# A change to a kernel

A Trainium2 kernel in raw Bass. Each change is traced through the code before it is run; then its result is given, and at the end why.

## The inputs

From the reference program:

~~~python
D_MODEL = 1024
BATCH = 1
SEQ = 1024
DEPTH = 1
CTX_LEN = 256
GRID_W = 64
D_MIX = D_MODEL
W_A = D_MIX // 4
W_B = D_MIX // 4
W_C = D_MIX // 4
W_D = D_MIX - W_A - W_B - W_C
MLSTM_HEADS = 4
MLSTM_HD = W_A // MLSTM_HEADS
MLSTM_CHUNK = 64
SGU_GROUPS = 4
SGU_GD = W_B // SGU_GROUPS
SGU_CHUNK = 128
CONV_WIDTH = 31
CONV_PAD = CONV_WIDTH // 2
S5_P = 16
S5_GROUPS = W_D // S5_P
S5_N = 64
D_FF = -(-8 * D_MODEL // (3 * 256)) * 256
ALPHA = (2 * DEPTH) ** 0.25
BETA = (8 * DEPTH) ** -0.25
LN_EPS = 1e-5
OFF_B = 4 * W_A + 4 * MLSTM_HEADS
OFF_C = OFF_B + 2 * W_B
OFF_D = OFF_C + 2 * W_C
P_IN = OFF_D + W_D
_first_inputs = first_inputs
_narrow_inputs = first_inputs
CHUNK = 64
Q_BLOCK = 128
PLE_DIM = 256
EPS = 1e-6
ROPE_THETA = 500000.0
RET_HEADS = 8
RET_DK = 64
RET_DV = 64
RET_THETA = 10000.0
RET_W = RET_HEADS * RET_DV
DSA_HEADS = 8
DSA_HEAD_DIM = 64
DSA_ROPE = DSA_HEAD_DIM // 4
DSA_NOPE = DSA_HEAD_DIM - DSA_ROPE
DSA_LATENT = 128
DSA_VDIM = 64
TOPK_MAX = 256
def setup_inputs(seed=0):
    out = dict(first_inputs(seed))
    for name, value in second_inputs(seed + 1).items():
        if name != "x":
            out[name + "_2"] = value
    return out
def setup_inputs(seed=0):
    import zlib
    import numpy as np
    out = dict(_drawn_inputs(seed))
    spreads = {}
    factors = {'s5_glu_b': 8.0,
     'norm_mix_2': 7.404,
     'ret_norm_2': 8.0,
     'kv_norm_2': 8.0,
     'w_uk_2': 5.832,
     'norm_ple_2': 64.0,
     'p_2': 3.643,
     'w_ple_gate_2': 5.474,
     'w_ple_proj_2': 3.646}
    for name, (base, spread) in spreads.items():
        noise = np.random.default_rng([zlib.crc32(name.encode()), seed]).standard_normal(out[name].shape)
        drawn = base * np.exp(spread * noise) if base else spread * noise
        out[name] = jnp.asarray(drawn.astype(out[name].dtype))
    for name, factor in factors.items():
        out[name] = (out[name] * factor).astype(out[name].dtype)
    return out
~~~

## The kernel

This version passes the check below. Parts that the changes do not touch are left out, as marked.

~~~python
import math
import numpy as np
import concourse.bass as bass
from concourse import mybir
F32 = mybir.dt.float32
I32 = mybir.dt.int32
FR = mybir.dt.float32r
ALU = mybir.AluOpType
ACT = mybir.ActivationFunctionType
AX = mybir.AxisListType
P = 128
T = 1024
# ... lines 13 to 15 left out
NT = T // P
# ... lines 17 to 22 left out
DFF = 2816
NF = DFF // P
# ... lines 25 to 79 left out
        self.nc, self.I, self.out = nc, I, out
# ... lines 81 to 164 left out
    nc, I = K.nc, K.I
# ... lines 166 to 180 left out
    S = K.s5S = {n: K.sem("s5p_" + n) for n in "in cin bin ldtx part sinin sinout rot chain bychain pchain".split()}
# ... lines 182 to 307 left out
        mm = K.nc.tensor.matmul(bank[32 * j:32 * j + 2, :], K.ones[r, 0:2], K.brow[g][r, :], start=first, stop=False)
# ... lines 309 to 311 left out
        mm = K.nc.tensor.matmul(bank[32 * j:32 * j + 2, :], K.cols[:, :, t], w[:, j * HALF:(j + 1) * HALF],
                                start=first, stop=(t == KT - 1))
# ... lines 314 to 430 left out
    nc, I = K.nc, K.I
# ... lines 432 to 437 left out
    S = K.s5S
# ... lines 439 to 446 left out
    mm, ev = K.sem("s5_mm"), K.sem("s5_ev")
# ... lines 448 to 714 left out
def stage_mixers(K):
    nc, I = K.nc, K.I
# ... lines 717 to 785 left out
    names = ("prm rows mm ev qp sor xr hadd readout centred squared rooted cons apr gcp ycp sel conv ctmm sgn wst bmm bdone ycn yc_tr yc_ev yb_tr yb_ev "
             "g1 g2 g3 gx gmm ga gb colmm colev st lfr away pr qn ptr smm pvmm nr ker umm hr yam yae eps1 eps2 chain pchain").split()
    S = {n: K.sem("mx_" + n) for n in names}
# ... lines 789 to 800 left out
    with nc.Block() as block:
# ... lines 802 to 906 left out
        def _(pe):
# ... lines 908 to 994 left out
            def update(n):
                step, d = steps[n]
                if step == NL - 1:
                    return
                pe.wait_ge(S["ker"], n + 1)
                if n >= 4:
                    pe.wait_ge(S["st"], n - 1)
                for h in range(HEADS):
                    o = (h // 2) * HX
                    last = nc.tensor.matmul(grown(n)[(h % 2) * HD:(h % 2 + 1) * HD, o:o + HX], ke[n % 4][:, h, :], vx[:, order[d][step], h, :],
                                            start=True, stop=True)
                last.then_inc(S["umm"], 1)
# ... lines 1007 to 1018 left out
            for m in range(2 * NCT):
                update(m)
# ... lines 1021 to 1028 left out
            for n in range(2 * NCT, len(steps)):
                update(n)
# ... lines 1031 to 1048 left out
            def turn_rows(half):
                pe.wait_ge(S["hr"], half + 1)
# ... lines 1051 to 1187 left out
        def _(dve):
# ... lines 1189 to 1367 left out
            for half in range(2):
# ... lines 1369 to 1373 left out
                v.tensor_tensor(wide, wide, so[:, t, :], ALU.mult).then_inc(S["hr"], 1)
def join_programs(K):
    nc, I = K.nc, K.I
# ... lines 1377 to 1389 left out
    mm, mev, sq, x1r, hr, tr, thi, chain = (K.sem("jn_" + n) for n in "mm mev sq x1r hr tr thi chain".split())
# ... lines 1391 to 1423 left out
    def turn(pe, i):
        pe.wait_ge(hr, i + 1)
# ... lines 1426 to 1508 left out
    def vector(dve, first_rows, early, during):
# ... lines 1510 to 1517 left out
        for i in range(NT):
# ... lines 1519 to 1542 left out
            v.tensor_tensor(h[i % 4][:], h[i % 4][:], K.MOD[:, 3 * D:4 * D], ALU.add).then_inc(hr, 1)
    J = Kept(nc, I, None)
    J.sync, J.gpsimd, J.tensor, J.scalar, J.vector = sync, gpsimd, tensor, scalar, vector
    J.mm, J.mev, J.x1r, J.hr, J.stored, J.thi, J.turn, J.take = mm, mev, x1r, hr, stored, thi, turn, take
# ... lines 1547 to 1565 left out
LEAD = 4
BLOCK = {1: 0, 2: 1, 6: 2, 5: 3, 7: 4, 4: 5, 3: 6}
PAIRED = (6, 5, 7, 4, 3)
IN_UNITS = [(p, f) for p in (1, 2) for f in range(LEAD)]
IN_UNITS += [(p, f + s) for f in range(0, LEAD, 2) for p in PAIRED for s in range(2)]
IN_UNITS += [(p, LEAD) for p in (1, 2, 6, 5, 7)]
for _f in range(LEAD, NF - 2):
    IN_UNITS += [(1, _f + 1), (4, _f), (2, _f + 1), (3, _f), (6, _f + 1), (5, _f + 1), (7, _f + 1)]
IN_UNITS += [(1, NF - 1), (4, NF - 2), (2, NF - 1), (6, NF - 1), (5, NF - 1), (7, NF - 1), (3, NF - 2), (4, NF - 1), (3, NF - 1)]
OUT_UNITS = [(g, f) for g in range(3) for f in range(NF)]
KEPT = 2
def stage_join_ffn(K):
    nc, I = K.nc, K.I
    KH = KT // 2
    J = join_programs(K)
    NI = len(IN_UNITS)
    NU = NI + len(OUT_UNITS)
    NS = NF - KEPT
    at_unit = {x: u for u, x in enumerate(IN_UNITS)}
    main_kb = (((20, 22), (0, 2), (116, 124), (118, 126), (120, 128), (122, 130), (8, 10)),
               ((104, 106), (108, 110), (48, 56), (50, 58), (52, 60), (54, 62), (12, 14)))
    lead_kb = (main_kb[0][0:2], main_kb[1][0:2], ((112, 114), (4, 6)), ((64, 66), (68, 70)))
    def block_tiles(name, raw_kb, hi_kb, raw=None):
        return (K.at(f"ff_{name}r", raw_kb, [P, KH, P]) if raw is None else raw, K.at(f"ff_{name}h", hi_kb, [P, KH, P], FR), K.at(f"ff_{name}l", raw_kb, [P, KH, P], FR))
    pair_raw = [K.at(f"ff_w{s}p", main_kb[s][4][0], [P, 2, KH, P]) for s in range(2)]
    main = [[block_tiles(f"w{s}{j}", *kb, pair_raw[s][:, j - 4] if j in (4, 5) else None) for j, kb in enumerate(main_kb[s])] for s in range(2)]
    lead = [[block_tiles(f"e{f}{j}", *kb) for j, kb in enumerate(lead_kb[f])] for f in range(LEAD)]
    row_kb = {1: (164, 172), 2: (180, 188), 6: (32, 24), 5: (40, 132), 7: (80, 148), 4: (88, 140), 3: (96, 156)}
    row_high = {p: K.at(f"ff_rh{p}", h, [P, KH, HALF], FR) for p, (h, l) in row_kb.items()}
    row_low = {p: K.at(f"ff_rl{p}", l, [P, KH, HALF], FR) for p, (h, l) in row_kb.items()}
    row_raw = {1: K.XT[:, 0, 0:KH], 2: K.XT[:, 0, KH:], 5: K.XT[:, 0, 0:KH], 4: K.XT[:, 0, KH:], 7: K.XT[:, 1, 0:KH], 3: K.XT[:, 1, KH:],
               6: K.at("ff_r6", row_kb[6][1], [P, KH, HALF])}
    first = [K.at(f"ff_c{s}", kb, [P, HALF]) for s, kb in enumerate((76, 78, 196))] + [K.wsT[:].rearrange("p a b -> p (a b)")]
    second = [K.at(f"ff_d{s}", kb, [P, HALF]) for s, kb in enumerate((16, 72))]
    third = [K.at(f"ff_u{s}", kb, [P, HALF]) for s, kb in enumerate((18, 74))]
    def place(half, f):
        if half:
            return second[f % 2]
        return first[f if f < LEAD else f % 2]
    hid_kb = (((180, 182), (104, 106)), ((184, 186), (112, 114)), ((20, 22), (188, 190)), ((172, 174), (192, 194)), ((176, 178), (108, 110)),
              ((24, 26), (28, 30)), ((32, 34), (36, 38)), ((132, 134), (40, 42)), ((136, 138), (44, 46)), ((148, 150), (152, 154)),
              ((80, 82), (84, 86)), ((116, 118), (120, 122)), ((124, 126), (128, 130)), ((140, 142), (88, 90)), ((144, 146), (92, 94)),
              ((96, 98), (100, 102)), ((156, 158), (160, 162)), ((48, 50), (52, 54)), ((56, 58), (60, 62)), ((12, 14), (18, 74)),
              ((76, 64), (16, 66)), ((78, 68), (72, 70)))
    hid_raw = [[K.at(f"ff_hr{f}{t}", kb[0], [P, HALF]) for t, kb in enumerate(of)] for f, of in enumerate(hid_kb[0:NS])]
    hid_raw += [[place(t, f) for t in range(2)] for f in range(NS, NF)]
    hid_low = [[K.at(f"ff_hl{f}{t}", kb[0], [P, HALF], FR) for t, kb in enumerate(of)] for f, of in enumerate(hid_kb)]
    hid_high = [[K.at(f"ff_hh{f}{t}", kb[1], [P, HALF], FR) for t, kb in enumerate(of)] for f, of in enumerate(hid_kb)]
    slot_kb = ((4, 6), (0, 2), (164, 166), (168, 170), (8, 10), (24, 26), (32, 34))
    out_slots = [(K.at(f"ff_o{s}r", r, [P, HALF]), K.at(f"ff_o{s}h", h, [P, HALF], FR), K.at(f"ff_o{s}l", r, [P, HALF], FR))
                 for s, (r, h) in enumerate(slot_kb)]
    cycles = ((0, 1, 2, 3, 4), (4, 0, 1), (5, 6, 0, 1, 4))
    slot_of = [cycles[g][f % len(cycles[g])] for g, f in OUT_UNITS]
    def last_user(q):
        return max((r for r in range(q) if slot_of[r] == slot_of[q]), default=-1)
    def use_of(q):
        return sum(slot_of[r] == slot_of[q] for r in range(q + 1))
    K.ynT = K.at("ynT", 164, [P, 2, KT, HALF])
    g2 = K.g2
    lead_in = [[K.sem(f"ff_lin{f}{j}") for j in range(2)] for f in range(LEAD)]
    main_in = [[K.sem(f"ff_min{s}{j}") for j in range(3)] for s in range(2)]
    out_in = [n for pair in lead_in for n in pair][0:len(slot_kb)]
    NB = 4
    back_in = [K.sem(f"ff_bin{s}") for s in range(NB)]
    sm, sm4, hi, lo, mm, xs, xhi, xlo, s1, c11, cu2, cu3, c22, c12, sl0, sl1, hd0, hd1 = (
        K.sem("ff_" + n) for n in "sm sm4 hi lo mm xs xhi xlo s1 c11 cu2 cu3 c22 c12 sl0 sl1 hd0 hd1".split())
    lhi, llo, bhi, blo, om, oh, oea, oed = (K.sem("ff_" + n) for n in "lhi llo bhi blo om oh oea oed".split())
    kept_st = [[K.sem(f"ff_kst{t}{s}") for s in range(2)] for t in range(2)]
    lead_st = [K.sem(f"ff_lst{s}") for s in range(2)]
    K.x2 = nc.dram_tensor("x2", (T, D), F32, kind="Internal").ap()
    hid = nc.dram_tensor("ff_hid", (NS, 2, P, HALF), F32, kind="Internal").ap()
    K.fe_x = [K.at(f"fe_x{s}", kb, [P, D]) for s, kb in enumerate((144, 20, 88))]
    E = {n: K.sem("ff_e" + n) for n in "back x sq x2 ss h chain".split()}
    stored, K.fe_y_in = [K.sem(f"ff_st{s}") for s in range(2)], [K.sem(f"ff_yin{s}") for s in range(2)]
    st, mv, rs, ss = K.prm[:, 0:12].rearrange("p (a b) -> p a b", a=2), K.prm[:, 12:14], K.prm[:, 14:15], K.prm[:, 16:20]
    K.fe_rows = K.at("fe_rows", 132, [P, 3, D])
    K.fe_x_in, K.fe_rows_in = [K.sem(f"fe_xin{s}") for s in range(3)], K.sem("fe_rin")
    w1 = I["w_ffn_in"][0].rearrange("(h k p) (a f) -> p h k a f", p=P, h=2, a=2)
    w2 = I["w_ffn_out"][0].rearrange("(f p) n -> f p n", p=P)
    def rows_of(i):
        return K.ynT[:, 0, :, i * P:(i + 1) * P]
# ... lines 1647 to 1657 stand in the diff
            return
        if half == 0 and f < 2 * LEAD - 2 and f >= LEAD:
# ... lines 1660 to 1665 stand in the diff
        @block.sync
        def _(sp):
            J.sync(sp)
            def lead_load(f, j):
                sp.dma_start(lead[f][j][0][:], w1[:, j, :, 0, f * P:(f + 1) * P]).then_inc(lead_in[f][j], 16)
            def main_load(f, j):
                sp.dma_start(main[f % 2][j][0][:], w1[:, j, :, 0, f * P:(f + 1) * P]).then_inc(main_in[f % 2][j], 16)
            def pair_load(f):
                for h in range(2):
                    sp.dma_start(pair_raw[f % 2][:, h], w1[:, h, :, 1, f * P:(f + 1) * P]).then_inc(main_in[f % 2][2], 16)
            def out_load(q):
                g, f = OUT_UNITS[q]
                if last_user(q) >= 0:
                    sp.wait_ge(om, last_user(q) + 1)
                elif g == 2:
                    sp.wait_ge(om, NF + 5 + f + 1)
                n = slice(0, HALF) if g == 0 else slice(HALF, D)
                sp.dma_start(out_slots[slot_of[q]][0][:], w2[f][:, n]).then_inc(out_in[slot_of[q]], 16)
            def back_load(f):
                if f >= NB:
                    sp.wait_ge(back_in[f % NB], 32 * (f // NB))
                for t in range(2):
                    if t == 0 and 2 <= f < LEAD:
                        sp.wait_ge(lead_st[f - 2], 16)
                    else:
                        sp.wait_ge(kept_st[t][f % 2], 16 * stores(t, f))
                    sp.dma_start(hid_raw[f][t][:], hid[f, t]).then_inc(back_in[f % NB], 16)
            lead_load(0, 0)
            sp.wait_ge(J.x1r, NT - 1)
            lead_load(1, 0)
            lead_load(2, 0)
            sp.wait_ge(J.mm, NT)
            lead_load(3, 0)
            lead_load(0, 1)
            lead_load(2, 1)
            lead_load(3, 1)
            sp.wait_ge(J.x1r, NT)
            lead_load(1, 1)
            pair_load(0)
            sp.wait_ge(J.thi, 12)
            pair_load(1)
            for j in range(2):
                for f in range(2):
                    sp.wait_ge(mm, at_unit[1 + j, f] + 1)
                    main_load(f, j)
            for f in range(2, NF):
                for j in range(2):
                    if f - 2 < LEAD:
                        sp.wait_ge((sm, sm4)[j], (3 * (f - 2) + 3, f - 1)[j])
                    else:
                        sp.wait_ge(mm, at_unit[1 + j, f - 2] + 1)
                    main_load(f, j)
                sp.wait_ge(mm, at_unit[4, f - 2] + 1)
                pair_load(f)
            out_load(0)
            sp.wait_ge(mm, at_unit[2, NF - 2] + 1)
            out_load(1)
            sp.wait_ge(mm, at_unit[1, NF - 1] + 1)
            out_load(2)
            out_load(3)
            sp.wait_ge(mm, at_unit[2, NF - 1] + 1)
            for f in range(0, 5):
                back_load(f)
            for f, p in ((5, 6), (7, 5), (9, 7)):
                sp.wait_ge(mm, at_unit[p, NF - 1] + 1)
                back_load(f)
                back_load(f + 1)
            sp.wait_ge(mm, at_unit[3, NF - 2] + 1)
            out_load(4)
            back_load(11)
            back_load(12)
            sp.wait_ge(mm, at_unit[4, NF - 1] + 1)
            back_load(13)
            back_load(14)
            sp.wait_ge(mm, at_unit[3, NF - 1] + 1)
            for f in range(15, NS):
                if f == NS - 1:
                    sp.wait_ge(hd1, NF)
                back_load(f)
                out_load(f - 10)
            for q in range(10, len(OUT_UNITS)):
                if q == 2 * NF:
                    sp.wait_ge(om, 2 * NF)
                    for n in J.stored:
                        sp.wait_ge(n, 16 * NT // 2)
                    for r, name in enumerate(("ln2_w", "ln2_b", "norm_mix_2")):
                        sp.dma_start(K.fe_rows[:, r, :], I[name].to_broadcast([P, D])).then_inc(K.fe_rows_in, 16)
                    for i in range(2):
                        sp.dma_start(K.fe_x[i][:], K.x1[i * P:(i + 1) * P, :]).then_inc(K.fe_x_in[i], 16)
                out_load(q)
        @block.gpsimd
# ... lines 1757 to 1765 stand in the diff
            for i in range(4):
                pool.wait_ge(E["x2"], i + 1)
                pool.dma_start(K.x2[i * P:(i + 1) * P, :], K.fe_x[i % 2][:]).then_inc(stored[i % 2], 16)
                pool.wait_ge(stored[i % 2], 16 * (i // 2 + 1))
                pool.wait_ge(E["h"], i + 1)
                pool.dma_start(K.fe_x[i % 2][:], K.x1[(i + 2) * P:(i + 3) * P, :]).then_inc(K.fe_y_in[i % 2], 16)
# ... lines 1772 to 1779 stand in the diff
                engine.wait_ge(lead_in[f][p - 1], 16)
            elif p < 3:
                engine.wait_ge(main_in[f % 2][p - 1], 16 * loads_before(f))
            elif p == 4:
                engine.wait_ge(main_in[f % 2][2], 32 * loads_before(f))
            elif p == 3:
                engine.wait_ge(sm4, f + 1)
            else:
                engine.wait_ge(sm, 3 * f + {5: 1, 6: 2, 7: 3}[p])
        @block.scalar
        def _(act):
            def high(u):
                if u < NI:
                    p, f = IN_UNITS[u]
                    r, h, l = in_tiles(u)
                    if u in (1, 2):
                        act.wait_ge(J.x1r, NT - 1)
                    elif u == 3:
                        act.wait_ge(J.mm, NT)
                    elif u == 5:
                        act.wait_ge(J.x1r, NT)
                    elif (p, f) == (6, 0):
                        for n in J.stored:
                            act.wait_ge(n, 16 * NT // 2)
                    elif (p, f) == (6, 1):
                        act.wait_ge(J.thi, 2 * NT)
                    wait_raw(act, u)
                    if f >= 2 and not (f < LEAD and p < 3):
                        before = (p, f - 2)
                        act.wait_ge(mm, at_unit[before] + 1)
                else:
                    q = u - NI
                    r, h, l = out_slots[slot_of[q]]
                    act.wait_ge(out_in[slot_of[q]], 16 * use_of(q) + 16)
                nc.scalar.activation(h[:], r[:], ACT.Copy).then_inc(hi, 1)
            def first_high():
                act.wait_ge(J.thi, NT)
                for k in range(KH):
                    nc.scalar.activation(row_high[1][:, k, :], row_raw[1][:, k, :], ACT.Copy).then_inc(xhi, 1)
            def ahead():
                for u in range(3):
                    high(u)
                act.wait_ge(J.mm, NT)
                for k in range(KH):
                    nc.scalar.activation(row_high[2][:, k, :], row_raw[2][:, k, :], ACT.Copy).then_inc(xhi, 1)
            def tile_high(p, i, sums):
                c = slice(i * P, (i + 1) * P)
                if sums:
                    act.wait_ge(xs, sums)
                nc.scalar.activation(row_high[p][:, :, c], row_raw[p][:, :, c], ACT.Copy).then_inc(xhi, 1)
            def back_high(f):
                act.wait_ge(back_in[f % NB], 32 * (f // NB + 1))
                for t in range(2):
                    nc.scalar.activation(hid_high[f][t][:], hid_raw[f][t][:], ACT.Copy).then_inc(bhi, 1)
            def late_high(t, f):
                act.wait_ge((hd0, hd1)[t], f + 1)
                nc.scalar.activation(hid_high[f][t][:], hid_raw[f][t][:], ACT.Copy).then_inc(lhi, 1)
            def evict(h, n, bank):
                nc.scalar.activation(K.ynT[:, h, n, :], K.bank[bank][:], ACT.Copy, scale=g2[:, n:n + 1]).then_inc(oea, 1)
            J.scalar(act, first_high, ahead)
            for u in range(NU):
                if u >= 1 and u - 1 in turn_after:
                    J.take(act, turn_after[u - 1])
                for n in {5: (), 6: (8,), 7: (9,), 8: (10, 11)}.get(u, (u + 3,)):
                    if n < NU:
                        high(n)
                    if NI <= n < NI + NS:
                        back_high(n - NI)
                if u == 3:
                    for i in range(2):
                        tile_high(6, i, 3 * i + 2)
                elif u == 4:
                    tile_high(6, 2, 8)
                elif u == 6:
                    tile_high(6, 3, 11)
                elif u == 7:
                    for i in range(4):
                        tile_high(5, i, 0)
                elif u == 9:
                    for i in range(4):
# ... lines 1860 to 1866 left out
                for d, done in ((1, u - 1), (2, u - 2)):
                    if not 0 <= done < NI:
                        continue
                    p, f = IN_UNITS[done]
                    if d == 1 and p == 2:
                        act.wait_ge(c11, f + 1)
                        nc.scalar.activation(place(0, f)[:], place(0, f)[:], ACT.Silu).then_inc(sl0, 1)
                    elif d == 1 and p == 3:
                        act.wait_ge(c12, f + 1)
                        nc.scalar.activation(place(1, f)[:], place(1, f)[:], ACT.Silu).then_inc(sl1, 1)
                    elif d == 2 and p in (4, 3) and f >= NS:
                        late_high((4, 3).index(p), f)
                if u < NI:
                    p, f = IN_UNITS[u]
                    a = K.bank[f % 4][:]
                    if p == 1:
                        stored_wait(act, 0, f)
                        act.wait_ge(mm, u + 1)
                        nc.scalar.activation(place(0, f)[:], a, ACT.Copy).then_inc(s1, 1)
                    elif p == 6:
                        stored_wait(act, 1, f)
                        act.wait_ge(mm, u + 1)
                        nc.scalar.activation(place(1, f)[:], a, ACT.Copy).then_inc(cu2, 1)
                    elif p == 7:
                        if f >= 2:
                            act.wait_ge(hd1, f - 1)
                        act.wait_ge(mm, u + 1)
                        nc.scalar.activation(third[f % 2][:], a, ACT.Copy).then_inc(cu3, 1)
                if u == NI + NF - 1:
                    act.wait_ge(oh, 1)
                    for n in (0, 2):
                        evict(0, n, n)
                elif u == NI + NF + 3:
                    act.wait_ge(om, NF + 3)
                    for n in (0, 2):
                        evict(1, n, 4 + n)
                elif u == SIDE - 1:
                    act.wait_ge(om, 2 * NF)
                    for n in (4, 6):
                        evict(0, n, n - 4)
                j = u - SIDE
                if j >= 2 and j % 5 == 2 and j // 5 < 4:
                    i = j // 5
                    act.wait_ge(E["sq"], 2 * i + 1)
                    nc.scalar.activation(rs, rs, ACT.Sqrt).then_inc(E["sq"], 1)
                elif j >= 2 and j % 5 == 4 and j // 5 < 4:
                    i = j // 5
                    act.wait_ge(E["x2"], i + 1)
                    rms_root(K, act, wide(K.fe_x[i % 2][:]), rows_of(i), ss[:, i:i + 1], E["ss"], i)
            act.wait_ge(om, 3 * NF)
            for n in (4, 6):
                evict(1, n, n)
        @block.vector
        def _(dve):
            v = nc.vector
            link = Link(v, E["chain"])
            def norm(i):
                x = K.fe_x[i % 2]
                dve.wait_ge(E["back"], i + 1)
                dve.wait_ge(K.fe_x_in[i] if i < 2 else K.fe_y_in[i % 2], 16)
                for b in range(2):
                    c = slice(b * HALF, (b + 1) * HALF)
                    last = v.scalar_tensor_tensor(out=x[:, c], in0=x[:, c], scalar=ALPHA, in1=K.bank[2 * (i % 2) + b][:], op0=ALU.mult, op1=ALU.add)
                last.then_inc(E["x"], 1)
                dve.wait_ge(E["x"], i + 1)
                for b in range(2):
                    link(v.bn_stats(st[:, b, :], x[:, b * HALF:(b + 1) * HALF]))
                link(v.bn_aggr(mv, st))
                v.tensor_scalar(rs, mv[:, 1:2], LN_EPS, None, ALU.add).then_inc(E["sq"], 1)
            def spread(i):
                x = K.fe_x[i % 2]
                dve.wait_ge(K.fe_rows_in, 48)
                link(v.scalar_tensor_tensor(out=x[:], in0=x[:], scalar=mv[:, 0:1], in1=K.fe_rows[:, 0, :], op0=ALU.subtract, op1=ALU.mult))
                dve.wait_ge(E["sq"], 2 * i + 2)
                link(v.reciprocal(rs, rs))
                v.scalar_tensor_tensor(out=x[:], in0=x[:], scalar=rs, in1=K.fe_rows[:, 1, :], op0=ALU.mult, op1=ALU.add).then_inc(E["x2"], 1)
            def weigh(i):
                dve.wait_ge(E["ss"], 2 * i + 2)
                link(v.reciprocal(ss[:, i:i + 1], ss[:, i:i + 1]))
                v.scalar_tensor_tensor(out=rows_of(i), in0=wide(K.fe_x[i % 2][:]), scalar=ss[:, i:i + 1], in1=wide(K.fe_rows[:, 2, :]),
# ... lines 1947 to 1975 stand in the diff
            def tile_low(p, i, highs):
                c = slice(i * P, (i + 1) * P)
                dve.wait_ge(xhi, highs)
                v.tensor_tensor(row_low[p][:, :, c], row_raw[p][:, :, c], row_high[p][:, :, c].bitcast(F32), ALU.subtract).then_inc(xlo, 1)
            def tile_sum(out, a, b, i):
                c = slice(i * P, (i + 1) * P)
                v.tensor_tensor(row_raw[out][:, :, c], row_raw[a][:, :, c], row_raw[b][:, :, c], ALU.subtract).then_inc(xs, 1)
            def crossed(i, before):
                dve.wait_ge(J.thi, 2 * (4 + i) + 2)
                dve.wait_ge(xlo, KH)
                tile_sum(5, 7, 1, i)
                dve.wait_ge(xs, before + 1)
                tile_sum(6, 3, 5, i)
                dve.wait_ge(xlo, 2 * KH)
                dve.wait_ge(xs, before + 2)
                tile_sum(4, 2, 6, i)
            def back_low(f):
                dve.wait_ge(bhi, 2 * f + 2)
                for t in range(2):
                    v.tensor_tensor(hid_low[f][t][:], hid_raw[f][t][:], hid_high[f][t][:].bitcast(F32), ALU.subtract).then_inc(blo, 1)
            def late_low(t, f):
                dve.wait_ge(lhi, 2 * (f - NS) + t + 1)
                v.tensor_tensor(hid_low[f][t][:], hid_raw[f][t][:], hid_high[f][t][:].bitcast(F32), ALU.subtract).then_inc(llo, 1)
            def evict(h, n, bank):
                v.tensor_scalar(K.ynT[:, h, n, :], K.bank[bank][:], g2[:, n:n + 1], None, ALU.mult).then_inc(oed, 1)
            def first_rows():
                for k in range(KH):
                    piece_low(1, k, k + 1)
            def early(n):
                low(0) if n == 0 else (low(1), low(2))
            def during():
                low(3)
                for k in range(KH):
# ... lines 2009 to 2018 stand in the diff
                    low(u + 2)
                    if NI <= u + 2 < NI + NS:
                        back_low(u + 2 - NI)
                if u == 2:
                    for i in range(2):
                        crossed(i, 3 * i)
                elif u == 3:
                    crossed(2, 6)
                    for i in range(2):
                        tile_low(6, i, 2 * KH + i + 1)
                elif u == 4:
                    tile_low(6, 2, 2 * KH + 3)
                elif u == 6:
                    tile_low(6, 3, 2 * KH + 4)
                elif u == 7:
                    for i in range(4):
                        tile_low(5, i, 2 * KH + 5 + i)
                elif u == 8:
                    for i in range(4):
                        tile_sum(7, 3, 7, i)
                elif u == 9:
                    for i in range(4):
                        tile_low(7, i, 2 * KH + 9 + i)
                elif u == 11:
                    for i in range(4):
                        tile_low(4, i, 2 * KH + 13 + i)
                elif u == 12:
                    for i in range(4):
                        tile_low(3, i, 2 * KH + 17 + i)
                for d, done in ((1, u - 1), (2, u - 2)):
                    if not 0 <= done < NI:
                        continue
                    p, f = IN_UNITS[done]
                    if d == 1 and p == 3:
                        dve.wait_ge(sl1, f + 1)
                        dve.wait_ge(c22, f + 1)
                        v.tensor_tensor(place(1, f)[:], place(1, f)[:], third[f % 2][:], ALU.mult).then_inc(hd1, 1)
                    elif d == 2 and p in (4, 3) and f >= NS:
                        late_low((4, 3).index(p), f)
                if u < NI:
                    p, f = IN_UNITS[u]
                    if p == 2:
                        dve.wait_ge(s1, f + 1)
                        dve.wait_ge(mm, u + 1)
                        v.tensor_tensor(place(0, f)[:], place(0, f)[:], K.bank[4 + f % 2][:], ALU.add).then_inc(c11, 1)
                    elif p == 7:
                        dve.wait_ge(cu3, f + 1)
                        v.tensor_tensor(third[f % 2][:], third[f % 2][:], K.bank[6 + f % 2][:], ALU.add).then_inc(c22, 1)
                    elif p == 4:
                        dve.wait_ge(sl0, f + 1)
                        dve.wait_ge(mm, u + 1)
                        v.tensor_tensor(place(0, f)[:], place(0, f)[:], K.bank[f % 4][:], ALU.mult).then_inc(hd0, 1)
                    elif p == 3:
                        dve.wait_ge(cu2, f + 1)
                        dve.wait_ge(mm, u + 1)
                        v.tensor_tensor(place(1, f)[:], place(1, f)[:], K.bank[6 + f % 2][:], ALU.add).then_inc(c12, 1)
                if u == NI + NF - 1:
                    dve.wait_ge(oh, 1)
                    for n in (1, 3):
                        evict(0, n, n)
                elif u == NI + NF + 3:
                    dve.wait_ge(om, NF + 3)
                    for n in (1, 3):
                        evict(1, n, 4 + n)
                elif u == SIDE - 1:
                    dve.wait_ge(om, 2 * NF)
                    for n in (5, 7):
                        evict(0, n, n - 4)
                j = u - SIDE
                if j >= 2 and j // 5 < 4:
                    if j % 5 == 2:
                        norm(j // 5)
                    elif j % 5 == 3:
                        spread(j // 5)
                if j >= 5 and j % 5 == 0:
                    weigh(j // 5 - 1)
            dve.wait_ge(om, 3 * NF)
            for n in (5, 7):
                evict(1, n, n)
        @block.tensor
        def _(pe):
# ... lines 2100 to 2109 left out
            for u, (p, f) in enumerate(IN_UNITS):
# ... lines 2111 to 2145 left out
            for q, (g, f) in enumerate(OUT_UNITS):
                pe.wait_ge(lo, NI + q + 1)
                r, wh, wl = out_slots[slot_of[q]]
                for h in range(2):
                    if g and h != g - 1:
                        continue
                    if g == 0:
                        if f < NS:
                            pe.wait_ge(blo, 2 * f + h + 1)
                        else:
                            pe.wait_ge(llo, 2 * (f - NS) + h + 1)
                    for n in range(4):
                        bank = 4 * h + n
                        if f == 0:
                            if g == 0 and h == 0 and n < 2:
                                pe.wait_ge(hd0, NS + n + 1)
                            elif g == 0 and h == 1:
                                pe.wait_ge((c11, c12)[n // 2], NS + n % 2 + 1)
                            elif g:
                                pe.wait_ge((oea, oed)[n % 2], 2 * g - 1 + n // 2)
                        for i, (w, x) in enumerate(((wh, hid_high), (wh, hid_low), (wl, hid_high))):
                            last = nc.tensor.matmul(K.bank[bank][:], w[:, n * P:(n + 1) * P], x[f][h][:], start=(f == 0 and i == 0), stop=(f == NF - 1 and i == 2))
                    if q == NF - 1 and h == 0:
# ... lines 2169 to 2172 left out
def stage_first_end(K):
    nc, I = K.nc, K.I
# ... lines 2175 to 2182 left out
    mm, mev, sq, x2r, ssr, rcp, hs, hr, tr, thi, tev, chain = (K.sem("fe_" + n) for n in "mm mev sq x2r ssr rcp hs hr tr thi tev chain".split())
# ... lines 2184 to 2192 left out
    with nc.Block() as block:
# ... lines 2194 to 2219 left out
        def _(pe):
# ... lines 2221 to 2227 left out
            def turn(i):
                if i >= 4:
                    pe.wait_ge(hr, i - 3)
# ... lines 2231 to 2262 left out
        def _(act):
# ... lines 2264 to 2277 left out
            def scale(n):
                act.wait_ge(rcp, n + 1)
                act.wait_ge(hs, n + 1)
                nc.scalar.activation(h[n % 2][:], h[n % 2][:], ACT.Copy, scale=ss[:, n:n + 1]).then_inc(hr, 1)
# ... lines 2282 to 2367 left out
    nc, I = K.nc, K.I
# ... lines 2369 to 2399 left out
    S = {**K.pj, **{n: K.sem("pj_" + n) for n in names}}
# ... lines 2401 to 2670 left out
    nc, I = K.nc, K.I
    J = RH // 2
# ... lines 2673 to 2695 left out
    S = {n: K.sem("rt_" + n) for n in names}
# ... lines 2697 to 2931 left out
    nc, I = K.nc, K.I
    J = AH // 2
# ... lines 2934 to 2947 left out
    S = {n: K.sem("at_" + n) for n in names}
# ... lines 2949 to 3136 left out
def stage_second_end(K):
    nc, I = K.nc, K.I
# ... lines 3139 to 3151 left out
    names = "mtr mhi mlo ptr ptev omm oev ssr hr htr hhi hlo ghi glo pmm gmm gr used x4 ssr2 outr chain".split()
    S = {n: K.sem("se_" + n) for n in names}
# ... lines 3154 to 3159 left out
    with nc.Block() as block:
# ... lines 3161 to 3186 left out
        def _(pe):
# ... lines 3188 to 3195 left out
            def turn(i):
                pe.wait_ge(S["hr"], i + 1)
# ... lines 3198 to 3288 left out
        def _(dve):
# ... lines 3290 to 3319 left out
            for i in range(NT):
                residual(1, i)
                if i:
                    scale(i - 1, h[(i - 1) % 2][:], S["ssr"], ss, 0, S["hr"])
                if i >= 2:
                    low(S["hhi"], i - 2, 2 * (i % 2), S["hlo"])
            scale(NT - 1, h[1][:], S["ssr"], ss, 0, S["hr"])
# ... lines 3327 to 3342 left out
def kernel(**inputs):
# ... lines 3344 to 3346 left out
    arrays = {f"in_{name}": np.ascontiguousarray(a) for name, a in {**inputs, **constants()}.items()}
    I = {name[3:]: nc.dram_tensor(name, a.shape, mybir.dt.from_np(a.dtype), kind="ExternalInput").ap() for name, a in arrays.items()}
# ... lines 3349 to 3351 left out
~~~

## The check

Each version is built for the chip and then run in the instruction-level simulator with its race detector on. The run must end, and the outputs must be finite and agree with the reference within bounds. A version can fail by a data race, a semaphore race, a deadlock, NaN or inf, wrong values, a read of memory that it has not written, or a refusal by the build. The simulator fills memory that was never written with NaN and refuses most reads of bytes that still belong to an earlier tile.

## Change 1, to the kernel above

~~~diff
--- before.py
+++ after.py
@@ -1647,11 +1647,6 @@
     def wide(x):
         return x.rearrange("p (k n) -> p k n", k=KT)
     turn_after = {0: 4, 1: 5, 2: 6, 5: 7}
-    sums_at = {6: 0, 7: 1, at_unit[6, 2] - 2: 2, at_unit[6, 3] - 2: 3, at_unit[1, 4] - 2: 4}
-    sums_at.update({at_unit[1, f] - 4: f for f in range(LEAD + 1, NF)})
-    sum4_at = {u: f for u, f in sums_at.items() if f < LEAD}
-    sum4_at.update({at_unit[2, f] - 4: f for f in range(LEAD + 1, NF)})
-    sum4_at[at_unit[1, 4] - 1] = 4
     SIDE = NI + 2 * NF
     def stored_wait(engine, half, f):
         if half == 0 and 2 <= f < LEAD:
@@ -1660,6 +1655,8 @@
             engine.wait_ge(kept_st[0][f % 2], 16)
         elif f >= 2:
             engine.wait_ge(kept_st[half][f % 2], 16 * stores(half, f - 2))
+    def loads_before(f):
+        return f // 2 + 1
     def stores(half, f):
         return sum(1 for g in range(f % 2, f + 1, 2) if half or not 2 <= g < LEAD)
     with nc.Block() as block:
@@ -1757,9 +1754,33 @@
         def _(pool):
             def nothing():
                 return
+            def weight_sums(f):
+                r = [t[0] for t in main[f % 2]]
+                pool.wait_ge(main_in[f % 2][2], 32 * loads_before(f))
+                if f >= 2:
+                    pool.wait_ge(mm, at_unit[5, f - 2] + 1)
+                nc.gpsimd.tensor_tensor(r[3][:], r[4][:], r[5][:], ALU.add).then_inc(sm, 1)
+                pool.wait_ge(main_in[f % 2][0], 16 * loads_before(f))
+                pool.wait_ge(sm, 3 * f + 1)
+                if f >= 2:
+                    pool.wait_ge(mm, at_unit[6, f - 2] + 1)
+                nc.gpsimd.tensor_tensor(r[2][:], r[3][:], r[0][:], ALU.subtract).then_inc(sm, 1)
+                nc.gpsimd.tensor_tensor(r[4][:], r[0][:], r[4][:], ALU.subtract).then_inc(sm, 1)
+            def weight_sum4(f):
+                r = [t[0] for t in main[f % 2]]
+                pool.wait_ge(main_in[f % 2][1], 16 * loads_before(f))
+                pool.wait_ge(sm, 3 * f + 2)
+                if f >= 2:
+                    pool.wait_ge(mm, at_unit[3, f - 2] + 1)
+                else:
+                    pool.wait_ge(J.hr, NT)
+                nc.gpsimd.tensor_tensor(r[6][:], r[1][:], r[2][:], ALU.subtract).then_inc(sm4, 1)
             J.gpsimd(pool, nothing)
-            for f in range(NS):
-                for t in range(2):
+            for n in range(NF):
+                weight_sums(n)
+                weight_sum4(n)
+                due = () if n < LEAD - 1 else (0, 1) if n == LEAD - 1 else (n - 2,)
+                for f, t in [(f, t) for f in due for t in range(2)]:
                     pool.wait_ge((hd0, hd1)[t], f + 1)
                     sem = lead_st[f - 2] if t == 0 and 2 <= f < LEAD else kept_st[t][f % 2]
                     pool.dma_start(hid[f, t], place(t, f)[:]).then_inc(sem, 16)
@@ -1772,8 +1793,6 @@
         def in_tiles(u):
             p, f = IN_UNITS[u]
             return lead[f][p - 1] if f < LEAD and p < 3 else main[f % 2][BLOCK[p]]
-        def loads_before(f):
-            return f // 2 + 1
         def wait_raw(engine, u):
             p, f = IN_UNITS[u]
             if f < LEAD and p < 3:
@@ -1947,29 +1966,14 @@
                                        op0=ALU.mult, op1=ALU.mult).then_inc(E["h"], 1)
             def low(u):
                 r, h, l = in_tiles(u) if u < NI else out_slots[slot_of[u - NI]]
+                if u < NI:
+                    p, f = IN_UNITS[u]
+                    if f >= LEAD or p > 2:
+                        dve.wait_ge(sm, 3 * f + 3)
+                        if p > 1:
+                            dve.wait_ge(sm4, f + 1)
                 dve.wait_ge(hi, u + 1)
                 v.tensor_tensor(l[:], r[:], h[:].bitcast(F32), ALU.subtract).then_inc(lo, 1)
-            def weight_sums(f):
-                r = [t[0] for t in main[f % 2]]
-                dve.wait_ge(main_in[f % 2][2], 32 * loads_before(f))
-                if f >= 2:
-                    dve.wait_ge(mm, at_unit[5, f - 2] + 1)
-                v.tensor_tensor(r[3][:], r[4][:], r[5][:], ALU.add).then_inc(sm, 1)
-                dve.wait_ge(main_in[f % 2][0], 16 * loads_before(f))
-                dve.wait_ge(sm, 3 * f + 1)
-                if f >= 2:
-                    dve.wait_ge(mm, at_unit[6, f - 2] + 1)
-                v.tensor_tensor(r[2][:], r[3][:], r[0][:], ALU.subtract).then_inc(sm, 1)
-                v.tensor_tensor(r[4][:], r[0][:], r[4][:], ALU.subtract).then_inc(sm, 1)
-            def weight_sum4(f):
-                r = [t[0] for t in main[f % 2]]
-                dve.wait_ge(main_in[f % 2][1], 16 * loads_before(f))
-                dve.wait_ge(sm, 3 * f + 2)
-                if f >= 2:
-                    dve.wait_ge(mm, at_unit[3, f - 2] + 1)
-                else:
-                    dve.wait_ge(J.hr, NT)
-                v.tensor_tensor(r[6][:], r[1][:], r[2][:], ALU.subtract).then_inc(sm4, 1)
             def piece_low(p, k, highs):
                 dve.wait_ge(xhi, highs)
                 v.tensor_tensor(row_low[p][:, k, :], row_raw[p][:, k, :], row_high[p][:, k, :].bitcast(F32), ALU.subtract).then_inc(xlo, 1)
@@ -2009,10 +2013,6 @@
                     piece_low(2, k, KH + k + 1)
             J.vector(dve, first_rows, early, during)
             for u in range(NU):
-                if u in sums_at:
-                    weight_sums(sums_at[u])
-                if u in sum4_at:
-                    weight_sum4(sum4_at[u])
                 if u == 6:
                     crossed(3, 9)
                 if u >= 2 and u + 2 < NU:
~~~

### Trace

1. The diff, in its own order.
- `sums_at` and `sum4_at` are removed (DVE scheduling tables). `turn_after` stays.
- `loads_before` moves above the block, with an unchanged body.
- Pool: `weight_sums(f)` and `weight_sum4(f)` now issue on `nc.gpsimd`. They use `main[f % 2]` raw tiles r0 to r6 and semaphores `sm`, `sm4`, `main_in`, `mm`, `J.hr`. The stores to `hid` are interleaved through `due`.
- `low(u)` on DVE gains waits on `sm` and `sm4`.
- The DVE bodies and their calls at the top of the `u` loop are removed.

2. Operands. Each sum is a `tensor_tensor` add or subtract of F32 tiles [P, 4, 128] in SBUF. r4 and r5 are slices of `pair_raw`. No PSUM operand appears, so the Trainium skill's ban on GpSimd touching PSUM is not met. `loads_before` is defined before its first call, and `at_unit` exists already. Legal.

3. Stores. `NF` = 22 and `NS` = 20. n = 0 to 2 give nothing, n = 3 gives 0 and 1, n = 4 gives 2, and n = 21 gives 19. All of 0 to 19 are stored once in rising order, so the `kept_st` and `lead_st` counts are unchanged.

4. Unit numbers. Units 0–3 are (1,0..3) and 4–7 are (2,0..3). Then (6,0)8, (6,1)9, (5,0)10, (5,1)11, (7,0)12, (7,1)13, (4,0)14, (4,1)15, (3,0)16, (3,1)17. The f = 2,3 pairs fill 18 to 27 likewise. Next come (1,4)28, (2,4)29, (6,4)30, (5,4)31, (7,4)32, (1,5)33, (4,4)34, (2,5)35, (3,4)36, (6,5)37, (5,5)38, (7,5)39, (1,6)40.

5. What did DVE program order guard, now that it is gone? `low` writes l over the raw bytes, since both use `raw_kb`. r0 is read by both subtractions of `weight_sums`: `low` of p = 1, f >= 4 now waits `sm` 3f+3. r1 is read by `weight_sum4`: p = 2, f >= 4 waits `sm4` f+1. r2 to r6 (p = 6, 5, 7, 4, 3) wait for both. For f < 4 and p < 3 the tiles are `lead`, which the sums never read. Every in-place split follows the reads of its raw tile.

6. Reloads and reuse. `main_load(f, 0)` for f = 2 to 5 waits `sm` 3(f-2)+3, and j = 1 waits `sm4` f-1. Later ones wait `mm` of (1,f-2) or (2,f-2), which follows `low`, hence the Pool reads. `pair_load(f)` waits `mm` of (4,f-2). Pool's writes to r3, r2 and r6 wait `mm` of (5,f-2), (6,f-2) and (3,f-2). r4 is overwritten in place after the new pair load. Closed.

7. Inside Pool: the second sum reads r3 after `pool.wait_ge(sm, 3 * f + 1)`. The third rewrites r4, whose first reader has finished by that same wait. `weight_sum4` waits 3f+2 and reads r2. Could the third operation raise `sm` before the second? The Trainium skill gives GpSimd strict FIFO per Q7 core, with completion only after all cores finish, so each core's share of the second precedes its share of the third. `sm` and `sm4` have one incrementing engine, and the values are unchanged. Core-to-core staleness does not arise because each core reads its own partitions, and waits stand there anyway.

8. First trips for deadlock. `weight_sums(0)` needs the pair load and `main_load(0,0)`, which needs `mm` 1. `weight_sum4(0)` needs `main_load(0,1)` (`mm` 5) and `J.hr` 8. f = 1 needs `mm` 6. DVE reaches `low(8)` at u = 6 and `low(9)` at u = 7, each needing only these. f = 2: SP's `pair_load(2)` needs `mm` 15 (unit 14), and `weight_sum4(2)` needs `mm` 17 (unit 16). DVE meets this in `low(18)` at u = 16, while unit 16's low part was issued at u = 14. PE can proceed.

9. f = 3: `weight_sum4(3)` needs `mm` 18, unit 17, whose low part was issued at u = 15. DVE meets it in `low(19)` at u = 17. ACT's `high(19)` at u = 16 needs `sm` 11, reachable after `mm` 17. Pool then stores 0 and 1, needing `hd1` 2, made by DVE at u = 18 after ACT's Silu at u = 18. ACT's Silu comes before its own `stored_wait(1, 2)` in u = 18, which needs only the store of tile 0, half 1. No cycle.

10. Does a later store sit behind a sum that needs the unit waiting for that store? ACT at (6,4), u = 30, waits for store 2 of half 1, which follows `weight_sum4(4)`: `mm` 27, unit 26. ACT at (1,6), u = 40, waits for store 4 of half 0, which follows `weight_sum4(6)`: `mm` 37, unit 36, with `pair_load(6)` at `mm` 35. Both precede the waiter. In general (1,f) needs (3,f-2), four units earlier, and hd values already produced.

11. DVE against stores: `low((1,5))` at u = 31 needs `sm` 18, so store 2 must have issued: `hd1` 3 comes at u = 27. For larger f, store f-3 needs (3,f-3), earlier than DVE's place at (5,f-1). Last trip: `weight_sum4(21)` needs `mm` of (3,19), and (1,21) needs store 19; (3,19) precedes (1,21). Closed.

12. First use of bytes. DVE previously ran the f = 0 sums after all its join work. Pool now writes r3 at 118 and r2 at 116 after `main_in[0][2]`, and that load followed `J.x1r` 8. For f = 1 (50 and 48) the load followed `J.thi` 12. r6 at 8 and 12 waits `J.hr` 8 directly. The join's tile addresses are left out, so an overlap at 116–120 after `x1r` cannot be shown. The neighbouring loads at 112 and 120 use the same or a weaker guard (7 and 8). No fault is shown.

13. Forecast. The riskiest new access is Pool's early write of r3 and r2 for f = 0, covered by the `main_in[0][2]` wait carrying `x1r` 8. The riskiest overlap in steady state, DVE's in-place split, is closed by `dve.wait_ge(sm, 3 * f + 3)` and `dve.wait_ge(sm4, f + 1)`. No cycle and no miscount were found, so a pass is expected.

Verdict before the run: it passes the check (chance of passing: 83 in 100).

### Result

The version passed the check. It also gave the right result on a Trainium2 chip.

## Why change 1 passed

A near version failed with a data race:

~~~text
RaceCondition: Single-core race (core 0)
WRITE(ff_w02l_4194) without proper synchronization with prior op READ(ff_w02r_4192) which is Pool instruction #204, but this WRITE is only synchronized with Pool instructions through #202.
Prior Instruction I-4901 :  PL TensorTensor wait:S[jn_hr]>=8 out=[dt.float32@ff_w06r_4202_set:[[512, 128], [1, 512]]] in=[dt.float32@ff_w01r_4189_set:[[512, 128], [1, 512]], dt.float32@ff_w02r_4192_set:[[512, 128], [1, 512]]] op=AluOpType.subtract  update:S[ff_sm4]++1
[cut]
~~~

From that version to this one:

~~~diff
--- before.py
+++ after.py
@@ -1780,6 +1780,6 @@
                 weight_sums(n)
                 weight_sum4(n)
-                f = n - 2
-                for t in range(2 if n >= 2 else 0):
+                due = () if n < LEAD - 1 else (0, 1) if n == LEAD - 1 else (n - 2,)
+                for f, t in [(f, t) for f in due for t in range(2)]:
                     pool.wait_ge((hd0, hd1)[t], f + 1)
                     sem = lead_st[f - 2] if t == 0 and 2 <= f < LEAD else kept_st[t][f % 2]
@@ -1967,4 +1967,10 @@
             def low(u):
                 r, h, l = in_tiles(u) if u < NI else out_slots[slot_of[u - NI]]
+                if u < NI:
+                    p, f = IN_UNITS[u]
+                    if f >= LEAD or p > 2:
+                        dve.wait_ge(sm, 3 * f + 3)
+                        if p > 1:
+                            dve.wait_ge(sm4, f + 1)
                 dve.wait_ge(hi, u + 1)
                 v.tensor_tensor(l[:], r[:], h[:].bitcast(F32), ALU.subtract).then_inc(lo, 1)
~~~

The easiest place to break is DVE's `low`. It writes `l` over the raw bytes, because `block_tiles` puts both at `raw_kb`. Formerly DVE ran the sums itself, ahead of `low` in its own stream. With the sums on Pool, ACT's `wait_raw` gives DVE, through `hi`, only what ACT's read needed: for `p` = 6, `f` = 0 that is `sm` 2.

The near run shows the gap. DVE's write of `ff_w02l` met Pool #204, the `weight_sum4(0)` subtraction reading `ff_w02r`, while ordered only through #202, likely the second sum. `dve.wait_ge(sm, 3 * f + 3)` and `dve.wait_ge(sm4, f + 1)` now close it. The rule, from code and message, is that an in-place write needs a wait that covers every other engine's read, directly or through a later increment.

The `due` hunk closes a second hazard, not run. With stores from `n` = 2, Pool would wait for `hd1` 1 before `weight_sums(3)`. ACT at `u` = 16 waits in `high(19)` for `sm` 11, yet the Silu feeding `hd1` 1 comes at `u` = 17. Issuing both stores at `n` = 3 breaks that cycle.

The trace in hindsight. The forecast was right. Step 5 decided it: it listed every raw tile that Pool reads and matched each to a new wait in `low`, including `ff_w02r`, the tile in the near version's message. Step 9 covered the other danger, finding that the stores of tiles 0 and 1 come after `weight_sum4(3)`. Step 12 rested on left-out addresses of the join's tiles; the passing run settles that doubt for this version in the simulator, and the right result on the chip agrees.

To carry over. When work moves from one engine to another, list each tile it reads that the old engine later overwrites in place, and check that the overwriter waits on the last such read. Then check that the new queue's waits cannot hold back sums needed by the engine that must satisfy them.
